# A change to a kernel

A Trainium2 kernel in raw Bass. Each change is traced through the code before it is run; then its result is given, and at the end why.

## The inputs

From the reference program:

~~~python
D_MODEL = 1024
BATCH = 1
SEQ = 512
DEPTH = 2
GRID_W = 64
CTX_LEN = 256
BRANCH_W = D_MODEL // 2
N_BRANCH = 3
M_HEADS = 4
M_DV = BRANCH_W // M_HEADS
M_DQK = M_DV // 2
M_CHUNK = 128
M_INIT = -1e30
POOL_GROUPS = 4
POOL_GC = BRANCH_W // POOL_GROUPS
POOL_WINDOWS = (2, 4, 8, 16)
NA_HEADS = 8
NA_DH = BRANCH_W // NA_HEADS
NA_KH = 8
NA_KW = 16
N_EXPERTS = 16
EXPERT_FF = D_MODEL
EC_FACTOR = 2
ROPE_BASE = 10000.0
RMS_EPS = 1e-6
N_MOD = 6
SPLIT_SIZES = (M_HEADS * M_DQK, M_HEADS * M_DQK, M_HEADS * M_DV, M_HEADS * M_DV, 4 * M_HEADS,
               POOL_GROUPS * POOL_GC, NA_HEADS * NA_DH, NA_HEADS * NA_DH, NA_HEADS * NA_DH,
               N_BRANCH * D_MODEL)
PROJ_W = sum(SPLIT_SIZES)
kernel_name = 'hybrid_mlstm_pool_natten_ecmoe_dit'
_drawn_inputs = setup_inputs
def setup_inputs(seed: int = 0) -> dict:
    key = jax.random.key(seed)
    ks = jax.random.split(key, 20)
    f32 = jnp.float32
    def nrm(k, shape, scale):
        return jax.random.normal(k, shape, f32) * scale
    D = D_MODEL
    lin = jnp.linspace(3.0, 6.0, M_HEADS, dtype=f32)
    gb_base = jnp.zeros((4, M_HEADS), f32).at[1].set(lin).at[3].set(lin)
    return {
        'x': nrm(ks[0], (BATCH, SEQ, D), 1.0),
        'c': nrm(ks[1], (BATCH, D), 1.0),
        'ctx': nrm(ks[2], (BATCH, CTX_LEN, D), 1.0),
        'c_ctx': nrm(ks[3], (D,), 1.0),
        'norm_gain': 1.0 + nrm(ks[4], (DEPTH, 4, D), 0.05),
        'ada_w': nrm(ks[5], (DEPTH, D, N_MOD * D), 0.5 * D ** -0.5),
        'ada_b': nrm(ks[6], (DEPTH, N_MOD * D), 0.02),
        'w_in': nrm(ks[7], (DEPTH, D, PROJ_W), D ** -0.5),
        'mlstm_gate_bias': gb_base[None] + nrm(ks[8], (DEPTH, 4, M_HEADS), 0.1),
        'pool_w': nrm(ks[9], (DEPTH, POOL_GROUPS, POOL_GC, POOL_GC), POOL_GC ** -0.5),
        'pool_scale': 1.0 + nrm(ks[10], (DEPTH, BRANCH_W), 0.1),
        'na_rpb': nrm(ks[11], (DEPTH, NA_HEADS, 2 * NA_KH - 1, 2 * NA_KW - 1), 0.1),
        'w_branch': nrm(ks[12], (DEPTH, N_BRANCH, BRANCH_W, D), BRANCH_W ** -0.5),
        'w_out': nrm(ks[13], (DEPTH, D, D), D ** -0.5),
        'router_w': nrm(ks[14], (DEPTH, D, N_EXPERTS), D ** -0.5),
        'w_gate': nrm(ks[15], (DEPTH, N_EXPERTS, D, EXPERT_FF), D ** -0.5),
        'w_up': nrm(ks[16], (DEPTH, N_EXPERTS, D, EXPERT_FF), D ** -0.5),
        'w_down': nrm(ks[17], (DEPTH, N_EXPERTS, EXPERT_FF, D), EXPERT_FF ** -0.5),
    }
def setup_inputs(seed=0):
    import zlib
    import numpy as np
    out = dict(_drawn_inputs(seed))
    spreads = {}
    factors = {'na_rpb': 3.789}
    for name, (base, spread) in spreads.items():
        noise = np.random.default_rng([zlib.crc32(name.encode()), seed]).standard_normal(out[name].shape)
        drawn = base * np.exp(spread * noise) if base else spread * noise
        out[name] = __import__('jax').numpy.asarray(drawn.astype(out[name].dtype))
    for name, factor in factors.items():
        out[name] = (out[name] * factor).astype(out[name].dtype)
    return out
~~~

## The kernel

This version passes the check below. Parts that the changes do not touch are left out, as marked.

~~~python
import concourse.bass as bass
from concourse import mybir
from contextlib import ExitStack
F32 = mybir.dt.float32
F32R = mybir.dt.float32r
U32 = mybir.dt.uint32
ALU = mybir.AluOpType
ACT = mybir.ActivationFunctionType
AX = mybir.AxisListType
D, S, CTX, DEPTH = 1024, 512, 256, 2
TOK = S + CTX
P = 128
KD = D // P
LT, CT = S // P, CTX // P
NT = LT + CT
BW = D // 2
KB = BW // P
MH, DV, DK = 4, 128, 64
NH, DH = 8, 64
GW, ROWS = 64, 8
NB, QC, KC = 4, 16, 32
# ... lines 22 to 31 left out
CW = 1360
# ... lines 33 to 64 left out
def build(nc, A, out):
    ctx = ExitStack()
    with ctx:
        def sb(name, width, dt=F32, parts=P):
            return ctx.enter_context(nc.sbuf_tensor(name, [parts, width], dt))
        made = {}
        def sem(name):
            if name not in made:
                made[name] = ctx.enter_context(nc.semaphore(name))
            return made[name]
# ... lines 75 to 78 left out
        x_raw = sb("x_sb", NT * D)[:, :]
        x_sb = x_raw.rearrange("p (t d) -> p t d", t=NT)
# ... lines 81 to 84 left out
        zone = sb("zone", ZW)
        def rounded(name, width, at_):
            return nc.alloc_sbuf_tensor_at(name, [P, width], F32R, offset=at_)[:, :]
        hi_r = rounded("hi_r", NT * D, zone_at).rearrange("p (k t) -> p k t", k=KD)
        lo_r = rounded("lo_r", NT * D, x_at).rearrange("p (k t) -> p k t", k=KD)
# ... lines 90 to 95 left out
        cst = sb("cst", CW)
# ... lines 97 to 100 left out
        def cut(area, off, pattern=None, width=None, parts=P, **k):
            ap = area[0:parts, off:off + width]
            return ap.rearrange(pattern, **k) if pattern else ap
# ... lines 104 to 121 left out
        mask_d = [cst[:, CMF:CMF + P], cst[:, CMB:CMB + P]]
        at = [0]
        def sm(width, pattern=None, **k):
            o = at[0]
            at[0] += width
            assert at[0] <= 3440
            return cut(small, o, pattern, width, **k)
        NP_ROWS = 100
        stage = [sm(P) for _ in range(DEPTH)]
        pcol = [sm(NP_ROWS) for _ in range(DEPTH)]
# ... lines 132 to 139 stand in the diff
        gbias = sm(16)
        gates = sm(NT * 16)
        def g64(n):
            return [sm(64, "p (r c) -> p r c", r=2) for _ in range(n)]
        lf, ga, gt1, mprev, mlast, amax, ucol, xp2 = g64(8)
        xpa = sm(192, "p (x r c) -> p x r c", x=3, r=2)
        xp0, xp1, xp3 = xpa[:, 0], xpa[:, 1], xpa[:, 2]
        dec2 = sm(24, "p (r c g) -> p r c g", r=2, c=NT)
        amx = sm(1)
        rden, dn = sm(4), sm(4)
        mx8 = sm(8)
        nmx = sm(4)
        mxA, mxS = [sm(16, "p (k s) -> p k s", k=KD) for _ in range(2)]
        rsum = sm(4)
# ... lines 154 to 160 stand in the diff
        qk_tm = cut(zone, 9216, "p (c n) -> p c n", 3072, c=NT)
        hsum = cut(zone, 12288, "p (c n) -> p c n", 3072, c=NT)
        o = Z0
# ... lines 164 to 236 left out
        PS = [ctx.enter_context(nc.psum_tensor(f"ps{i}", [P, 1024], F32)) for i in range(4)]
        def bank(j):
            return PS[j // 2][:, (j % 2) * 512:(j % 2) * 512 + 512]
        v_dram = [dram(f"v_dram{l}", (S, BW)) for l in range(DEPTH)]
        xn_dram = [dram(f"xn_dram{l}", (TOK, D)) for l in range(DEPTH)]
        x_dram = [dram(f"x_dram{l}", (S, D)) for l in range(DEPTH)]
        moe_dram = [dram("moe_dram0", (TOK, D))]
        mod_dram = dram("mod_dram", (2, D, 2))
        g_dram = [dram(f"g_dram{l}", (D, 2)) for l in range(DEPTH)]
        u_dram = [dram(f"u_dram{l}", (64, P)) for l in range(DEPTH)]
        units, filled = {}, [0] * 6
        def add(key, src, slot, pat, **k):
            filled[slot] += 1
            units[key] = (src, slot, filled[slot], pat, k)
# ... lines 251 to 257 stand in the diff
        ADA_STEP = {0: 4, 1: 5, 2: 6, 4: 7, 5: 8, 7: 9, 8: 10, 10: 11}
        O_BANKS = (6, 7, 0, 1, 2, 3)
        KN_ORDER = ((3, 0, 1, 2), (1, 3, 0, 2))
        moe_base = []
        for l in range(DEPTH):
            def nxt(key, src, slot):
                add((l,) + key, src, slot, None)
            def half_cols(name, half):
                c = dict(qk=C_QK, v=C_V, o=C_O, kn=C_KN, qn=C_QN, vn=C_VN, pu=C_PU)[name]
# ... lines 267 to 280 left out
        SPLITS = [(name, half) for name in ("qk", "v", "o", "kn", "qn", "vn", "pu") for half in HALVES.get(name, (0, 1))] \
# ... lines 282 to 294 left out
        def n1_dve(l, what, n):
            return 18 * l + {"rstd": n + n // 2 + 1, "xn": n + n // 2 + 2, "scale": 10, "low": 11 + n}[what]
# ... lines 297 to 310 left out
        def near_rows(l):
            return l > 0
        SETS = [[(0, 0, 64, 2, 0), (1, 64, 32, 4, 512)], [(0, 0, 64, 2, 0)]]
# ... lines 314 to 335 left out
        def _(pe):
            mm, tr = nc.tensor.matmul, nc.tensor.transpose
            def unit(key):
                src, slot, count, _, _ = units[key]
                pe.wait_ge(w_ready(slot), 16 * count)
# ... lines 341 to 343 left out
            def split_unit(l, *key):
                pe.wait_ge(sem("w_lo"), l * NSP + SPLITS.index(key) + 1)
# ... lines 346 to 365 left out
            def ada_columns(l, g, b):
# ... lines 367 to 369 left out
                i.then_inc(sem("ada_T"), 1)
            pe.wait_ge(sem("const_in"), 16)
            pe.wait_ge(sem("ones_set"), 1)
            for l in range(DEPTH):
                ph = NPH * l
                first = l == 0
                if first:
                    pe.wait_ge(sem("stage_in"), 80 * DEPTH)
# ... lines 378 to 381 left out
                def early_columns():
                    for t in range(NT):
                        if t % 2:
                            pe.wait_ge(sem("n1_dve"), n1_dve(l, "xn", t))
                        else:
                            pe.wait_ge(sem("n1_xn"), l * 3 + t // 2 + 1)
                        for k in range(3):
                            i = tr(PS[k][:, t * P:(t + 1) * P], xn[:, t, k * P:(k + 1) * P], ident)
                            if t == NT - 1:
                                i.then_inc(sem("n1_T"), 1)
# ... lines 392 to 395 left out
                ada_columns(l, 0, 7)
                if not first:
                    early_columns()
# ... lines 399 to 407 stand in the diff
                def to_columns(tag, tiles):
                    for k in range(KD):
                        if k == 0:
                            pe.wait_ge(sem(f"{tag}_xn"), l * NT + tiles)
                        if k >= 4:
                            pe.wait_ge(sem(f"{tag}_colL"), l * KD + k - 3)
                            if tiles > LT:
                                pe.wait_ge(sem(f"{tag}_colC"), l * KD + k - 3)
                        for t in range(tiles):
                            i = tr(PS[k % 4][:, t * P:(t + 1) * P], xn[:, t, k * P:(k + 1) * P], ident)
# ... lines 418 to 463 left out
                for u, name in enumerate(("qk", "v")):
                    banks = (QK_BANKS, V_BANKS)[u]
                    for half in range(2):
                        w = split_unit(l, name, half)
                        for t in range(NT):
                            if u and half == 0 and t:
# ... lines 470 to 478 stand in the diff
                            for k in range(4):
                                i = rows3(bank(banks[t]), 4 * half + k, k, t, w, half == 0 and k == 0, half == 1 and k == 3)
# ... lines 481 to 484 left out
                            if slot == 6:
                                select_gates()
                            if slot == 9:
# ... lines 488 to 670 left out
                for t in range(NT):
                    if t in (2, 3):
                        pe.wait_ge(sem("ada_read"), 3 * l + t)
# ... lines 674 to 742 left out
                def gain_rows(which, b):
                    for s in range(2):
# ... lines 745 to 747 left out
                        i.then_inc(sem(f"grow{which}"), 1)
# ... lines 749 to 804 left out
                def in_half(s, gi):
                    w = slot_ap(s).rearrange("p (k n) -> p k n", k=4)
                    _, c0, M, G, _ = SETS[l][gi]
# ... lines 808 to 813 left out
                def out_half(s, gi):
                    w = slot_ap(s).rearrange("p (k n) -> p k n", k=4)
                    _, _, M, G, _ = SETS[l][gi]
# ... lines 817 to 886 left out
        def _(act):
            A_ = nc.scalar.activation
            n_link = [0]
            def link(ins):
                n_link[0] += 1
                ins.then_inc(sem("act_link"), 1)
                act.wait_ge(sem("act_link"), n_link[0])
            def split(l, h):
                _, slot, count, _, _ = units[(l,) + SPLITS[h]]
                act.wait_ge(w_ready(slot), 16 * count)
                A_(unit_hi(slot, ring_r), unit_lo(slot), ACT.Copy).then_inc(sem("w_hi"), 1)
# ... lines 898 to 903 stand in the diff
                def root(tag, tiles):
                    A_(ssx[:, 0:tiles], ssx[:, 0:tiles], ACT.Sqrt, bias=epsc, scale=1.0 / D).then_inc(sem(f"{tag}_ss"), 1)
                if first:
                    act.wait_ge(sem("pcol"), 1)
                    A_(csil[:, :, 0:2], pcol[0][:, 0:16].rearrange("p (s k) -> p k s", s=2), ACT.Silu)\
                        .then_inc(sem("csil"), 1)
                def row_root(t):
                    link(A_(junk, x_sb[:, t, :], ACT.Square, accum_out=ssx[:, t:t + 1]))
                    A_(ssx[:, t:t + 1], ssx[:, t:t + 1], ACT.Sqrt, bias=epsc, scale=1.0 / D).then_inc(sem("n1_ss"), 1)
                def row_scaled(t):
                    act.wait_ge(sem("n1_dve"), n1_dve(l, "rstd", t))
                    A_(xn[:, t, :], x_sb[:, t, :], ACT.Copy, scale=rstd[:, t:t + 1]).then_inc(sem("n1_xn"), 1)
                if first:
                    act.wait_ge(sem("x_in"), 32)
# ... lines 918 to 923 left out
                else:
                    for t in range(NT + 1):
                        if t < NT:
                            act.wait_ge(sem(f"moe_in{t}"), 16)
                            link(A_(junk, xn[:, t, :], ACT.Square, accum_out=ss[:, t:t + 1]))
                            A_(ss[:, t:t + 1], ss[:, t:t + 1], ACT.Sqrt, bias=epsc, scale=1.0 / D).then_inc(sem("n3_ss"), 1)
# ... lines 930 to 937 left out
                def norm_cols(tag, tiles, dst, which):
                    if tag == "n2":
                        act.wait_ge(sem("n2_rstd"), l + 1)
                        for t in range(0, tiles, 2):
                            A_(xn[:, t, :], x_sb[:, t, :], ACT.Copy, scale=rstd[:, t:t + 1]).then_inc(sem("n2_xn"), 1)
                    else:
# ... lines 944 to 956 stand in the diff
                def u_load(u):
                    r, c = outs[u]
                    st = (FW, BWD)[r].index(c)
                    src = u_dram[l][32 * r + 4 * st:32 * r + 4 * st + 4, :].rearrange("(o h) t -> o (h t)", o=1)
                    act.dma_start(U[u % 3], src.to_broadcast([P, 512])).then_inc(sem(f"U_in{u % 3}"), 16)
                outs = scan_outputs(l)
                for t in range(NT):
                    act.wait_ge(sem("proj"), l * PER["proj"] + t + 1)
                    A_(qk_tm[:, t, 0:256], bank(QK_BANKS[t])[:, 0:256], ACT.Copy, scale=DK ** -0.5)
                    A_(qk_tm[:, t, 256:512], bank(QK_BANKS[t])[:, 256:512], ACT.Copy).then_inc(sem("proj_out"), 1)
                    if t == 0:
                        act.wait_ge(sem("gate_dve"), gate_dve(l, "fabs"))
                        link(A_(gt1[:, :, 0:24], gt1[:, :, 0:24], ACT.Exp, scale=-1.0))
                        A_(gt1[:, :, 0:24], gt1[:, :, 0:24], ACT.Ln, bias=1.0).then_inc(sem("softp"), 1)
# ... lines 971 to 980 left out
                def turned(j):
# ... lines 982 to 985 left out
                    A_(kT[:, :, c * P:(c + 1) * P], b4[:, 2:4, :], ACT.Copy).then_inc(sem("qkT"), 1)
                def decays(u):
# ... lines 988 to 990 left out
                    for h in range(MH):
                        i = A_(U[u % 3][:, h * P:(h + 1) * P], U[u % 3][:, h * P:(h + 1) * P], ACT.Exp,
                               bias=ga[:, r, 4 * st + h:4 * st + h + 1])
# ... lines 994 to 1015 left out
                for n in range(12):
                    r, c = n % 2, (FW, BWD)[n % 2][n // 2]
                    if c < nt(l):
# ... lines 1019 to 1025 left out
                        for h in range(MH):
                            x0 = 129 * (h // 2)
                            i = A_(qcs[u % 2][:, h, :], bank(2 + h % 2)[:, x0:x0 + 129], ACT.Copy,
                                   scale=xp0[:, r, 4 * (n // 2) + h:4 * (n // 2) + h + 1])
# ... lines 1030 to 1044 left out
                A_(hss[:, 0:4 * nt(l)], hss[:, 0:4 * nt(l)], ACT.Sqrt, bias=epsc, scale=1.0 / DV).then_inc(sem("hroot"), 1)
# ... lines 1046 to 1063 left out
                for f in KN_ORDER[l]:
                    act.wait_ge(sem("np"), l * PER["np"] + g + 1)
                    A_(knT[:, f, :], PS[f][:, 0:TOK], ACT.Copy).then_inc(sem("np_out"), 1)
# ... lines 1067 to 1090 left out
                def rows_B(grp):
# ... lines 1092 to 1094 left out
                    A_(rowB[grp % 2], bank(6 + grp % 2)[:, 256:512], ACT.Copy).then_inc(sem("a_B"), 1)
# ... lines 1096 to 1098 left out
                for t in range(NT):
# ... lines 1100 to 1102 left out
                    A_(vstage[t % 2] if t < LT else vctx[:, t - LT, :], bank(VN_BANKS[t]), ACT.Copy).then_inc(sem("np_out"), 1)
# ... lines 1104 to 1106 left out
                for n in range(len(steps)):
# ... lines 1108 to 1113 left out
                    A_(prT[n % 2][0][:, lo:512], bank(4)[:, lo:512], ACT.Copy).then_inc(sem("a_pT0"), 1)
# ... lines 1115 to 1130 left out
                def branch_hi(b, k):
                    A_(br_hi(b)[:, k, 0:TW(l)], brT[:, b, k, 0:TW(l)], ACT.Copy).then_inc(sem("br_hi"), 1)
                def split_branch(q):
                    act.wait_ge(sem(f"mg_in{q % 2}"), 16 * (6 * l + q // 2 + 1))
                    A_(branch_w(q, True, ring_r), branch_w(q, False), ACT.Copy).then_inc(sem("w_hi"), 1)
# ... lines 1136 to 1138 left out
                for n in range(3 * KD):
# ... lines 1140 to 1148 left out
                    A_(sg[f % 2][:, 0:TW(l)], PS[(f % 2) * 2 + 1][:, 0:TW(l)], ACT.Sigmoid).then_inc(sem("mg_sg"), 1)
                    if bi < 2 and 1 <= f <= KB:
                        branch_hi(bi + 1, f - 1)
                    if n in (19, 21):
                        act.wait_ge(sem("x_back"), l * PER["x_back"] + 32)
                        A_(wo_hi(0, n // 21), wo_lo(0, n // 21, False), ACT.Copy).then_inc(sem("br_hi"), 1)
                def wout_hi(h):
                    act.wait_ge(w_ready(1), 16 * units[l, "wout", 1][2])
                    A_(wo_hi(1, h), wo_lo(1, h, False), ACT.Copy).then_inc(sem("br_hi"), 1)
                wout_hi(0)
                phase_end(act, ph + 1)
                def put_rows(which, b):
                    for s in range(2):
                        act.wait_ge(sem(f"grow{which}"), 2 * l + s + 1)
                        i = A_(grow[:, s, :], PS[b + s][:, :], ACT.Copy)
                    i.then_inc(sem(f"growS{which}"), 1)
                for t in range(nt(l)):
                    A_(hi_r[:, :, t * P:(t + 1) * P], acc[:, :, t * P:(t + 1) * P], ACT.Copy).then_inc(sem("h_hi"), 1)
                    if t == 1:
                        wout_hi(1)
                for t in range(nt(l) + 1):
                    if t < nt(l):
                        act.wait_ge(sem("y"), l * PER["y"] + t + 1)
                        link(A_(yjunk, PS[2 + t % 2][:, :], ACT.Square, accum_out=ss[:, t:t + 1]))
                        A_(ss[:, t:t + 1], ss[:, t:t + 1], ACT.Sqrt, bias=epsc, scale=1.0 / D).then_inc(sem("yss"), 1)
# ... lines 1174 to 1180 left out
                A_(part[:, 0:TW(l)], PS[1][:, 0:TW(l)], ACT.Copy).then_inc(sem("part"), 1)
# ... lines 1182 to 1187 left out
                with act.Fori(0, NE) as e:
# ... lines 1189 to 1199 left out
                    A_(hidL.rearrange("p b g m -> p (b g m)"), bank(6), ACT.Copy).then_inc(sem("hidL"), 1)
# ... lines 1201 to 1209 left out
                if not first:
                    for t in range(LT):
                        act.wait_ge(sem("oh_add"), 4 * NE + t + 3)
                        link(A_(junk, xn[:, t, :], ACT.Square, accum_out=ss[:, t:t + 1]))
                        A_(ss[:, t:t + 1], ss[:, t:t + 1], ACT.Sqrt, bias=epsc, scale=1.0 / D).then_inc(sem("n3_ss"), 1)
        @block.vector
        def _(dve):
            V = nc.vector
            n_link = [0]
            def link(ins):
                n_link[0] += 1
                ins.then_inc(sem("dve_link"), 1)
                dve.wait_ge(sem("dve_link"), n_link[0])
            def ada_cols(l, g, b):
                dve.wait_ge(sem("ada_T"), 3 * l + g + 1)
                src = bank(b).rearrange("p (u q m) -> p u q m", u=4, q=4)[:, :, :, 0:2]
                V.tensor_tensor(modc[l][:, 16 * g:16 * g + 16, :].rearrange("p (u q) s -> p u q s", u=4), src,
                                pcol[l][:, 48 + 16 * g:64 + 16 * g].rearrange("p (u q) -> p u q", u=4)
                                .unsqueeze(3).to_broadcast([P, 4, 4, 2]), ALU.add).then_inc(sem("ada_read"), 1)
# ... lines 1229 to 1237 stand in the diff
                                     gcol[:, 2 * i + 1, :].unsqueeze(2).to_broadcast([P, 8, 2]), ALU.mult))
            def add_experts(l, t):
                dve.wait_ge(sem("n3_ss"), l * PER["n3_ss"] + t + 1)
                link(V.reciprocal(rstd[:, t:t + 1], ss[:, t:t + 1]))
                link(V.scalar_tensor_tensor(xn[:, t, :], xn[:, t, :], rstd[:, t:t + 1], grow[:, t // LT, :],
                                            ALU.mult, ALU.mult))
                V.tensor_tensor(x_sb[:, t, :], x_sb[:, t, :], xn[:, t, :], ALU.add).then_inc(sem("x_tile"), 1)
# ... lines 1245 to 1252 left out
            dve.wait_ge(sem("const_in"), 16)
            for l in range(DEPTH):
                ph = NPH * l
                first = l == 0
                if first:
# ... lines 1258 to 1263 stand in the diff
                    V.reciprocal(rstd[:, t:t + 1], ssx[:, t:t + 1]).then_inc(sem("n1_dve"), 1)
                    dve.wait_ge(sem("n1_dve"), n1_dve(l, "rstd", t))
                    if t % 2:
                        V.tensor_scalar(xn[:, t, :], x_sb[:, t, :], rstd[:, t:t + 1], None, ALU.mult).then_inc(sem("n1_dve"), 1)
# ... lines 1268 to 1270 left out
                else:
                    dve.wait_ge(sem("growS1"), l)
                    for t in range(NT):
                        add_experts(l - 1, t)
                        if t:
# ... lines 1276 to 1282 stand in the diff
                        dve.wait_ge(sem("n2_ss"), l + 1)
                        link(V.reciprocal(rstd[:, 0:tiles], ssx[:, 0:tiles]))
                        dve.sem_inc(sem("n2_rstd"), 1)
                        for t in range(1, tiles, 2):
                            V.tensor_scalar(xn[:, t, :], x_sb[:, t, :], rstd[:, t:t + 1], None, ALU.mult)\
                                .then_inc(sem("n2_xn"), 1)
# ... lines 1289 to 1305 stand in the diff
                V.memset(mprev[:, :, 0:4], NEG)
                dve.wait_ge(sem("gate_pe"), gate_pe(l, "gsel"))
                dve.wait_ge(sem("gw_in"), 48 * (l + 1))
                b7 = bank(7)
                g4 = gates.rearrange("p (r c x) -> p r c x", r=2, c=NT)
                link(V.tensor_tensor(g4, b7[:, 0:96].rearrange("p (r c x) -> p r c x", r=2, c=NT),
                                     gbias.rearrange("p (r x) -> p r x", r=2).unsqueeze(2).to_broadcast([P, 2, NT, 8]), ALU.add))
# ... lines 1313 to 1321 left out
                V.tensor_tensor(lf[:, :, 0:24], lf[:, :, 0:24], gt1[:, :, 0:24], ALU.subtract).then_inc(sem("gate_dve"), 1)
# ... lines 1323 to 1351 left out
                for t in range(LT):
                    dve.wait_ge(sem("proj_out"), l * PER["proj_out"] + t + 1)
                    qk = qk_tm[:, t, :].rearrange("p (h d) -> p h d", d=DK)
# ... lines 1355 to 1365 left out
                    V.tensor_tensor(qk_tm[:, t, :], t_rope[0], t_rope[1], ALU.add).then_inc(sem("rope"), 1)
# ... lines 1367 to 1431 left out
                def fin(grp):
                    kind, hg, b, _ = steps[grp * 2]
                    dve.wait_ge(sem("a_B"), l * PER["a_B"] + grp + 1)
                    src, mul = bank(6 + grp % 2)[:, 0:256], rowB[grp % 2]
                    if kind == "L":
                        dst = brT[:, 2, 2 * hg:2 * hg + 2, 0:S].rearrange("p f (r b q) -> p f r b q", r=ROWS, b=NB)[:, :, :, b, ::-1]
                        src, mul = [x.rearrange("p (f r q) -> p f r q", f=2, r=ROWS) for x in (src, mul)]
                    else:
                        dst = brT[:, 2, 2 * hg:2 * hg + 2, S + b * P:S + (b + 1) * P]
                        src, mul = [x.rearrange("p (f q) -> p f q", f=2) for x in (src, mul)]
                    V.tensor_tensor(dst, src, mul, ALU.mult).then_inc(sem("a_fin"), 1)
# ... lines 1443 to 1488 left out
                for n, gi in enumerate(POOL_ORDER):
                    w = WINDOWS[gi]
                    dve.wait_ge(sem("pu"), l * PER["pu"] + n + 1)
                    src, dst, step = pu, pA, 1
                    while step < w:
                        link(V.tensor_tensor(dst[:, gi, 0:PADW + 1 - 2 * step], src[:, gi, 0:PADW + 1 - 2 * step],
                                             src[:, gi, step:PADW + 1 - step], ALU.add))
                        src, dst, step = dst, (pB, pA)[dst is pB], 2 * step
# ... lines 1497 to 1513 left out
                for n in range(3 * KD):
                    bi, f = n // KD, n % KD
                    dve.wait_ge(sem("mg_sg"), l * PER["mg_sg"] + n + 1)
                    dst = sg[f % 2] if bi else acc[:, f]
                    V.tensor_tensor(dst[:, 0:TW(l)], sg[f % 2][:, 0:TW(l)], PS[(f % 2) * 2][:, 0:TW(l)],
                                    ALU.mult).then_inc(sem("mg_free"), 1)
# ... lines 1520 to 1523 left out
                for t in range(nt(l)):
                    dve.wait_ge(sem("h_hi"), l * PER["h_hi"] + KD + t + 1)
                    V.tensor_tensor(acc_r[:, :, t * P:(t + 1) * P], acc[:, :, t * P:(t + 1) * P],
                                    hi_r[:, :, t * P:(t + 1) * P].bitcast(F32), ALU.subtract).then_inc(sem("br_lo"), 1)
# ... lines 1528 to 1533 left out
                for t in range(nt(l)):
# ... lines 1535 to 1538 left out
                    V.tensor_tensor(x_sb[:, t, :], x_sb[:, t, :], ytmp[t % 2], ALU.add).then_inc(sem("y_free"), 1)
# ... lines 1540 to 1585 left out
                for s, c0, M, _, _ in SETS[l]:
                    i = V.tensor_scalar(idx_f[c0:c0 + M, :], bank(1)[c0:c0 + M, NE * s:NE * s + NE], float(S * s), None, ALU.add)
# ... lines 1588 to 1590 left out
                for g in range(len(SETS[l])):
                    V.tensor_copy(gval[:, g, :], bank(1)[:, 32 + 48 * g:48 + 48 * g])
                    i = V.tensor_copy(sidx[:, g, :] if first else idxf, bank(1)[:, 96 + 48 * g:112 + 48 * g])
# ... lines 1594 to 1600 stand in the diff
                        V.tensor_tensor(xeT[:, :, c0:c0 + cw], ps[:, :, c0:c0 + cw],
                                        eA[:, :, s:s + 1].to_broadcast([P, KD, cw]), ALU.mult)
                    dve.drain()
                    for s, c0, cw in [(0, 0, 64)] + ([(1, 64, 32)] if first else []):
                        i = V.tensor_tensor(xeT[:, :, c0:c0 + cw], xeT[:, :, c0:c0 + cw],
                                            eS[:, :, s:s + 1].to_broadcast([P, KD, cw]), ALU.add)
# ... lines 1607 to 1629 left out
                with dve.Fori(0, NE) as e:
# ... lines 1631 to 1649 left out
                    V.tensor_tensor(hidm[:, 0:512], gsil[:, 0:512], bank(3), ALU.mult).then_inc(sem("hid"), 1)
# ... lines 1651 to 1669 left out
        def _(pool):
            G = nc.gpsimd
            def split(l, h, parts=1):
                slot = units[(l,) + SPLITS[h]][1]
                if h < 2:
                    pool.wait_ge(w_ready(slot), 16 * units[(l,) + SPLITS[h]][2])
                    G.tensor_copy(unit_hi(slot, ring_r), unit_lo(slot)).then_inc(sem("p_hi"), 1)
# ... lines 1677 to 1684 left out
            pool.wait_ge(sem("const_in"), 16)
            for l in range(DEPTH):
# ... lines 1687 to 1700 left out
                def weighted(n):
# ... lines 1702 to 1704 left out
                    G.tensor_tensor(vws[n % 2], v_ext[:, (FW, BWD)[r][st]], xp1[:, r, 4 * st:4 * st + 4].unsqueeze(2)
                                    .to_broadcast([P, MH, 129]), ALU.mult).then_inc(sem("m_vw"), 1)
# ... lines 1707 to 1748 left out
                pool.dma_start(pw, A["pool_w"][l].rearrange("g p n -> p g n")).then_inc(sem("pw_in"), 16)
# ... lines 1750 to 1754 left out
                for n in range(3 * KD):
# ... lines 1756 to 1759 left out
                    if bi:
                        pool.wait_ge(sem("mg_free"), l * PER["mg_free"] + n + 1)
                        G.tensor_tensor(acc[:, f, 0:TW(l)], acc[:, f, 0:TW(l)], sg[f % 2][:, 0:TW(l)], ALU.add)\
                            .then_inc(sem("mg_added"), 1)
                    if n in (19, 21):
                        h = n // 21
                        pool.wait_ge(sem("br_hi"), l * PER["br_hi"] + 13 + h)
                        G.tensor_tensor(wo_lo(0, h), wo_lo(0, h, False), wo_hi(0, h).bitcast(F32), ALU.subtract)\
# ... lines 1768 to 1774 stand in the diff
                        pool.dma_start(dst.rearrange("p (h k) s -> p h (k s)", h=2),
                                       mod_dram[i].rearrange("(h p k) s -> p h (k s)", h=2, p=P)).then_inc(sem("mod_in"), 16)
                phase_end(pool, ph + 2)
# ... lines 1778 to 1793 left out
                with pool.Fori(0, NE) as e:
# ... lines 1795 to 1797 left out
                    if first:
# ... lines 1799 to 1801 left out
                        for g, (_, _, M, parts, c) in enumerate(SETS[l]):
                            W = D // parts
                            G.indirect_dma_start(moe_dram[l][0:TW(l), :].rearrange("t (j n) -> (t j) n", n=W),
                                                 bass.IndirectOffsetOnAxis(ap=iprev[:, g:g + 1], axis=0),
                                                 ytm[:, c:c + W], None, compute_op=ALU.add).then_inc(sem("y_added"), 16)
# ... lines 1807 to 1811 left out
        def _(sp):
            last = [None] * 6
            def load(key):
                src, slot, count, _, _ = units[key]
                if last[slot]:
                    sp.wait_ge(sem(last[slot][0]), last[slot][1])
                nk = src.shape[1]
# ... lines 1819 to 1833 stand in the diff
                        src = A["rpb"]
                        src = bass.AP(src.tensor, src.offset + (l * NH + hg * 4) * 15 * RPW + (7 - r) * RPW,
                                      [[1, QC], [15 * RPW, 4], [1, 496]])
                        sp.dma_start(tab[hg][r * QC:(r + 1) * QC, :, 0:496], src).then_inc(sem("tab_in"), 16)
                def load_values(grp):
# ... lines 1839 to 1841 left out
                    rows = v_dram[l].rearrange("(j c) n -> j c n", c=GW)
                    for j in range(ROWS):
                        sp.dma_start(vw[grp % 2][(j % 4) * KC:(j % 4 + 1) * KC, j // 4, :],
                                     rows[j, KSTART[b]:KSTART[b] + KC, :]).then_inc(sem(f"vw_in{grp % 2}"), 16)
# ... lines 1846 to 1850 left out
                def load_vectors():
                    sp.wait_ge(sem("pads_set"), 1)
                    sp.dma_start(gw[:, :, 0:16], w_in[l][:, C_G:C_G + 16].rearrange("(k p) n -> p k n", p=P)).then_inc(sem("gw_in"), 16)
# ... lines 1854 to 1862 stand in the diff
                    if key[1:] == ("pu", 1):
                        for i in range(2):
                            sp.wait_ge(sem(f"v_out{i}"), 32 * l + 32)
# ... lines 1866 to 1871 stand in the diff
                        for t in range(NT if l == 0 else 0):
                            sp.dma_start(moe_dram[l][t * P:(t + 1) * P, :], A["zeros"]).then_inc(sem("zero_out"), 16)
# ... lines 1874 to 1897 left out
                sp.dma_start(grow_y.rearrange("p d s -> p (d s)"), g_dram[l].rearrange("d s -> (d s)").unsqueeze(0).to_broadcast([P, 2 * D])).then_inc(sem("x_back"), 16)
                for s, t0, t1 in [(0, 0, LT), (1, LT, NT)][:len(streams(l))]:
                    src = (A["x"][0], A["ctx"][0])[s] if l == 0 else x_dram[l]
                    sp.dma_start(x_sb[:, t0:t1, :], src.rearrange("(t p) d -> p t d", p=P)).then_inc(sem("x_back"), 16)
# ... lines 1902 to 1917 left out
                if near_rows(l):
                    sp.wait_ge(sem("phase"), 4 * (NPH * l + 3))
                    sp.dma_start(iota, A["iota"]).then_inc(sem("iota_in"), 16)
# ... lines 1921 to 1923 left out
                        sp.sem_inc(sem("sp_turn"), 1)
                        expert_unit(e, s)
# ... lines 1926 to 1939 stand in the diff
                sp.wait_ge(sem("x_tile"), (DEPTH - 1) * PER["x_tile"] + t + 1)
                sp.dma_start(out[0, t * P:(t + 1) * P, :], x_sb[:, t, :]).then_inc(sem("out"), 16)
            sp.wait_ge(sem("out"), 16 * LT)
_INS = ["x", "c", "ctx", "c_ctx", "norm_gain", "ada_w", "ada_b", "w_in", "mlstm_gate_bias", "pool_w", "pool_scale",
# ... lines 1944 to 1962 left out
~~~

## The check

Each version is built for the chip and then run in the instruction-level simulator with its race detector on. The run must end, and the outputs must be finite and agree with the reference within bounds. A version can fail by a data race, a semaphore race, a deadlock, NaN or inf, wrong values, a read of memory that it has not written, or a refusal by the build. The simulator fills memory that was never written with NaN and refuses most reads of bytes that still belong to an earlier tile.

## Change 1, to the kernel above

~~~diff
--- before.py
+++ after.py
@@ -132,8 +132,9 @@
         csil = sm(KD * 32, "p (k m) -> p k m", k=KD)
         modc = [sm(96, "p (m s) -> p m s", m=48) for _ in range(DEPTH)]
         cA = [sm(16, "p (k s) -> p k s", k=KD) for _ in range(2)]
-        cS = [sm(16, "p (k s) -> p k s", k=KD) for _ in range(2)]
         cG = [sm(16, "p (k s) -> p k s", k=KD) for _ in range(2)]
+        def cS(l, i):
+            return modc[l][:, 24 * i:24 * i + 8, :]
         ss, ssx, rstd = sm(NT), sm(NT), sm(NT)
         gw = sm(KD * 32, "p (k n) -> p k n", k=KD)
         rw = sm(KD * 32, "p (k n) -> p k n", k=KD)
@@ -154,7 +155,6 @@
         rrec = sm(4)
         hss, hrr = sm(4 * NT), sm(4 * NT)
         epsc = sm(1)
-        hF = cut(zone, 18432, "p (k t) -> p k t", 6144, k=KD)
         part = cut(zone, 28976, None, TOK)
         brT = cut(zone, 6144, "p (b k t) -> p b k t", 9216, b=3, k=KB)
         Z0 = 15360
@@ -251,7 +251,7 @@
         w_in, ada, wbr, wout = A["w_in"], A["ada_w"], A["w_branch"], A["w_out"]
         def kn512(w, c):
             return w[:, c:c + 512].rearrange("(k p) n -> p k n", p=P)
-        ORDER = ((("ada", 0), 0), (("ada", 1), 1), (("ada", 2), 2), (("ada", 3), 0), (("qk", 0), 1), (("qk", 1), 2), (("v", 0), 0),
+        ORDER = ((("ada", 0), 0), (("ada", 1), 1), (("ada", 2), 2), (("ada", 3), 3), (("qk", 0), 1), (("qk", 1), 2), (("v", 0), 0),
                  (("v", 1), 1), (("ada", 4), 2), (("ada", 5), 0), (("ada", 6), 1), (("ada", 7), 2), (("ada", 8), 0), (("o", 0), 1),
                  (("ada", 9), 2), (("ada", 10), 0), (("ada", 11), 2), (("o", 1), 0), (("kn", 1), 2), (("kn", 0), 1), (("qn", 0), 0),
                  (("qn", 1), 2), (("vn", 0), 1), (("vn", 1), 0), (("pu", 0), 2), (("pu", 1), 0))
@@ -399,9 +399,8 @@
                 for k in range(3, KD):
                     if k == 3:
                         pe.wait_ge(sem("ada_read"), 3 * l + 1)
-                    else:
-                        for x in ("n1_colL", "n1_colC"):
-                            pe.wait_ge(sem(x), l * KD + k - 3)
+                    if k >= 4:
+                        pe.wait_ge(sem("n1_dve"), n1_dve(l, "low", k - 4))
                     for t in range(NT):
                         i = tr(PS[k % 4][:, t * P:(t + 1) * P], xn[:, t, k * P:(k + 1) * P], ident)
                     i.then_inc(sem("n1_T"), 1)
@@ -470,9 +469,7 @@
                                 pe.wait_ge(sem("proj_out"), l * PER["proj_out"] + t)
                             slot = 12 * u + 6 * half + t
                             if slot < 6 and slot % 2 == 0:
-                                for x in ("n1_colL", "n1_colC"):
-                                    pe.wait_ge(sem(x), l * KD + 5 + slot // 2)
-                                pe.wait_ge(sem("n1_dve"), n1_dve(l, "low", 3))
+                                pe.wait_ge(sem("n1_dve"), n1_dve(l, "low", 4 + slot // 2))
                             if slot == 6:
                                 pe.wait_ge(sem("n1_dve"), n1_dve(l, "low", KD - 1))
                                 gate_weights()
@@ -898,6 +895,15 @@
             def ada_rows(l, g, b):
                 act.wait_ge(sem("ada_done"), 12 * l + 4 * g + 4)
                 A_(modr[g], bank(b).rearrange("p (u n) -> p u n", u=4), ACT.Copy).then_inc(sem("ada_rows"), 1)
+            act.dma_start(cst[:, :], A["tables"]).then_inc(sem("const_in"), 16)
+            for l in range(DEPTH):
+                rows = ((0, 8, A["c"][0].rearrange("(k p) -> k p", p=P)),
+                        (8, 16, A["c_ctx"].rearrange("(k p) -> k p", p=P)),
+                        (16, 48, A["norm_gain"][l].rearrange("g (k p) -> (g k) p", p=P)),
+                        (48, 96, A["ada_b"][l].rearrange("(k p) -> k p", p=P)),
+                        (96, 100, A["pool_scale"][l].rearrange("(k p) -> k p", p=P)))
+                for r0, r1, src in rows:
+                    act.dma_start(stage[l][r0:r1, :], src).then_inc(sem("stage_in"), 16)
             for l in range(DEPTH):
                 ph = NPH * l
                 first = l == 0
@@ -944,13 +950,13 @@
                         act.wait_ge(sem("n1_dve"), n1_dve(l, "scale", 0))
                     for k in range(KD):
                         act.wait_ge(sem(f"{tag}_T"), l * KD + k + 1)
-                        A_(dst[:, k, 0:S], PS[k % 4][:, 0:S], ACT.Identity, bias=cS[which][:, k, 0:1],
-                           scale=cA[which][:, k, 0:1]).then_inc(sem(f"{tag}_colL"), 1)
-                        if tag == "n1":
+                        A_(PS[k % 4][:, 0:S] if dst is None else dst[:, k, 0:S], PS[k % 4][:, 0:S], ACT.Identity,
+                           bias=cS(l, which)[:, k, 0:1], scale=cA[which][:, k, 0:1]).then_inc(sem(f"{tag}_colL"), 1)
+                        if dst is None:
                             act.wait_ge(sem("n1_colL"), l * KD + k + 1)
                             act.wait_ge(sem("n1_colC"), l * KD + k + 1)
-                            A_(hi_r[:, k, :], hF[:, k, :], ACT.Copy).then_inc(sem("h_hi"), 1)
-                norm_cols("n1", NT, hF, 0)
+                            A_(hi_r[:, k, :], PS[k % 4][:, 0:TOK], ACT.Copy).then_inc(sem("h_hi"), 1)
+                norm_cols("n1", NT, None, 0)
                 split(l, 2)
                 act.wait_ge(sem("narrow"), 2 * l + 1)
                 A_(part, PS[3][:, 0:TOK], ACT.Copy).then_inc(sem("part"), 1)
@@ -1229,9 +1235,16 @@
                 dve.wait_ge(sem("ada_read"), 3 * l + g + 1)
             def in_scale(l, i):
                 gcol = pcol[l][:, 16:48].rearrange("p (g k) -> p g k", g=4)
-                V.tensor_copy(cS[i], modc[l][:, 24 * i:24 * i + 8, :])
-                link(V.tensor_scalar(cA[i], modc[l][:, 24 * i + 8:24 * i + 16, :], 1.0, None, ALU.add))
-                link(V.tensor_tensor(cA[i], cA[i], gcol[:, 2 * i, :].unsqueeze(2).to_broadcast([P, 8, 2]), ALU.mult))
+                link(V.tensor_tensor(cA[i], modc[l][:, 24 * i + 8:24 * i + 16, :],
+                                     gcol[:, 2 * i, :].unsqueeze(2).to_broadcast([P, 8, 2]), ALU.mult))
+            def first_scale(l, b):
+                dve.wait_ge(sem("ada_T"), 3 * l + 1)
+                gcol = pcol[l][:, 16:48].rearrange("p (g k) -> p g k", g=4)
+                src = bank(b).rearrange("p (u q m) -> p u q m", u=4, q=4)[:, :, :, 0:2]
+                link(V.tensor_tensor(src[:, 2:4], src[:, 2:4], pcol[l][:, 56:64].rearrange("p (u q) -> p u q", u=2)
+                                     .unsqueeze(3).to_broadcast([P, 2, 4, 2]), ALU.add))
+                link(V.tensor_tensor(cA[0].rearrange("p (u q) s -> p u q s", u=2), src[:, 2:4],
+                                     gcol[:, 0, :].rearrange("p (u q) -> p u q", u=2).unsqueeze(3).to_broadcast([P, 2, 4, 2]), ALU.mult))
             def out_gain(l, i):
                 gcol = pcol[l][:, 16:48].rearrange("p (g k) -> p g k", g=4)
                 link(V.tensor_tensor(cG[i], modc[l][:, 24 * i + 16:24 * i + 24, :],
@@ -1258,6 +1271,9 @@
                     dve.wait_ge(sem("stage_T"), 1)
                     for j in range(DEPTH):
                         link(V.tensor_copy(pcol[j], bank(0)[:, j * P:j * P + NP_ROWS]))
+                        for i in range(2):
+                            scale_b = pcol[j][:, 56 + 24 * i:64 + 24 * i]
+                            link(V.tensor_scalar(scale_b, scale_b, 1.0, None, ALU.add))
                     dve.sem_inc(sem("pcol"), 1)
                 def row_scaled(t):
                     dve.wait_ge(sem("n1_ss"), l * NT + t + 1)
@@ -1276,7 +1292,7 @@
                             row_scaled(t - 1)
                     row_scaled(NT - 1)
                 ada_cols(l, 0, 7)
-                in_scale(l, 0)
+                first_scale(l, 7)
                 dve.sem_inc(sem("n1_dve"), 1)
                 def norm_cols(tag, tiles, dst, which):
                     if tag == "n2":
@@ -1289,17 +1305,18 @@
                     if tiles > LT:
                         for k in range(KD):
                             dve.wait_ge(sem(f"{tag}_T"), l * KD + k + 1)
-                            V.tensor_scalar(dst[:, k, S:TOK], PS[k % 4][:, S:TOK], cA[which][:, k, 1:2],
-                                            cS[which][:, k, 1:2], ALU.mult, ALU.add).then_inc(sem(f"{tag}_colC"), 1)
+                            V.tensor_scalar(PS[k % 4][:, S:TOK] if dst is None else dst[:, k, S:TOK], PS[k % 4][:, S:TOK],
+                                            cA[which][:, k, 1:2], cS(l, which)[:, k, 1:2], ALU.mult, ALU.add)\
+                                .then_inc(sem(f"{tag}_colC"), 1)
                             if tag == "n1" and k:
                                 low_parts(k - 1)
                 def low_parts(k):
                     dve.wait_ge(sem("h_hi"), l * PER["h_hi"] + k + 1)
                     if k == 0 and not first:
                         dve.wait_ge(sem("x_out"), 16)
-                    V.tensor_tensor(lo_r[:, k, :], hF[:, k, :], hi_r[:, k, :].bitcast(F32), ALU.subtract)\
+                    V.tensor_tensor(lo_r[:, k, :], PS[k % 4][:, 0:TOK], hi_r[:, k, :].bitcast(F32), ALU.subtract)\
                         .then_inc(sem("n1_dve"), 1)
-                norm_cols("n1", NT, hF, 0)
+                norm_cols("n1", NT, None, 0)
                 low_parts(KD - 1)
                 V.memset(v_ext[:, :, :, DV:DV + 1], 1.0)
                 V.memset(Cst, 0.0)
@@ -1594,7 +1611,7 @@
                 link(i)
                 link(V.tensor_copy(icur[0:ns, :], gidx[0:ns, 0:1]))
                 phase_end(dve, ph + 3)
-                eA, eS = (mxA, mxS) if near_rows(l) else (cA[1], cS[1])
+                eA, eS = (mxA, mxS) if near_rows(l) else (cA[1], cS(l, 1))
                 def modulate(tag_e):
                     ps = PS[0][:, :].rearrange("p (k c) -> p k c", k=KD)
                     for s, c0, cw in [(0, 0, 64)] + ([(1, 64, 32)] if first else []):
@@ -1768,7 +1785,7 @@
                             .then_inc(sem("m_vw"), 1)
                 phase_end(pool, ph + 1)
                 if near_rows(l):
-                    for i, src in enumerate((cA[1], cS[1])):
+                    for i, src in enumerate((cA[1], cS(l, 1))):
                         pool.dma_start(mod_dram[i].rearrange("(k p) s -> p k s", p=P), src).then_inc(sem("mod_out"), 16)
                     pool.wait_ge(sem("mod_out"), 32)
                     for i, dst in enumerate((mxA, mxS)):
@@ -1819,15 +1836,6 @@
                 dst = slot_ap(slot)[:, 0:nk * src.shape[2]]
                 sp.dma_start(dst.rearrange("p (k n) -> p k n", k=nk), src).then_inc(w_ready(slot), 16)
                 last[slot] = released[key]
-            sp.dma_start(cst[:, :], A["tables"]).then_inc(sem("const_in"), 16)
-            for l in range(DEPTH):
-                rows = ((0, 8, A["c"][0].rearrange("(k p) -> k p", p=P)),
-                        (8, 16, A["c_ctx"].rearrange("(k p) -> k p", p=P)),
-                        (16, 48, A["norm_gain"][l].rearrange("g (k p) -> (g k) p", p=P)),
-                        (48, 96, A["ada_b"][l].rearrange("(k p) -> k p", p=P)),
-                        (96, 100, A["pool_scale"][l].rearrange("(k p) -> k p", p=P)))
-                for r0, r1, src in rows:
-                    sp.dma_start(stage[l][r0:r1, :], src).then_inc(sem("stage_in"), 16)
             for l in range(DEPTH):
                 def load_tables(hg):
                     for r in range(ROWS):
@@ -1854,9 +1862,6 @@
                     sp.dma_start(rw[:, :, 0:NE], A["router_w"][l].rearrange("(k p) n -> p k n", p=P)).then_inc(sem("gw_in"), 16)
                     sp.dma_start(gbias, A["mlstm_gate_bias"][l].rearrange("(o g) h -> o (g h)", o=1).to_broadcast([P, 16]))\
                         .then_inc(sem("gw_in"), 16)
-                if l == 0:
-                    sp.dma_start(x_sb[:, 0:LT, :], A["x"][0].rearrange("(t p) d -> p t d", p=P)).then_inc(sem("x_in"), 16)
-                    sp.dma_start(x_sb[:, LT:NT, :], A["ctx"][0].rearrange("(t p) d -> p t d", p=P)).then_inc(sem("x_in"), 16)
                 def early(k_):
                     return k_[0] > 0 and k_[1] == "ada" and k_[3] < 4
                 for key in [k_ for k_ in units if k_[0] == l and k_[1] not in ("bg", "wout") and not early(k_)]:
@@ -1866,6 +1871,9 @@
                         load_values(0)
                         load_values(1)
                     load(key)
+                    if key == (0, "ada", 0, 0):
+                        sp.dma_start(x_sb[:, 0:LT, :], A["x"][0].rearrange("(t p) d -> p t d", p=P)).then_inc(sem("x_in"), 16)
+                        sp.dma_start(x_sb[:, LT:NT, :], A["ctx"][0].rearrange("(t p) d -> p t d", p=P)).then_inc(sem("x_in"), 16)
                     if key[1:] == ("qk", 0):
                         load_vectors()
                     if key[1:] == ("vn", 0):
@@ -1926,14 +1934,13 @@
                 for s in range(6):
                     last[s] = ("unit_done", l * PER["unit_done"] + 6 * NE - 5 + s)
                 if l + 1 < DEPTH:
-                    for j in range(3):
+                    for j in range(4):
                         load((l + 1, "ada", l + 1, j))
                 if l == 0:
                     sp.wait_ge(sem("y_added"), 16 * len(SETS[l]) * NE)
                     for t in range(nt(l)):
                         sp.dma_start(xn[:, t, :], moe_dram[l][t * P:(t + 1) * P, :]).then_inc(sem(f"moe_in{t}"), 16)
                 if l + 1 < DEPTH:
-                    load((l + 1, "ada", l + 1, 3))
                     sp.wait_ge(sem("x_tile"), l * PER["x_tile"] + NT)
                     sp.dma_start(x_dram[l + 1].rearrange("(t p) d -> p t d", p=P), x_sb[:, 0:LT, :]).then_inc(sem("x_out"), 16)
             for t in range(LT):
~~~

### Trace

1. Hunks in order.
- 132: `cS` tiles become a view `modc[l][:, 24*i:24*i+8, :]`. 154: `hF` is removed.
- 251: unit ("ada", 3) moves from slot 0 to slot 3.
- 399 and 470: PE waits on `n1_colL`/`n1_colC` become waits on `n1_dve` "low".
- 898: the ACT queue takes the `cst` and `stage` loads; 1819 removes them from SP.
- 944: n1 results stay in `PS[k % 4]`, and `hi_r` is copied from there.
- 1229: `in_scale` drops its add of 1.0; `first_scale` reads and writes `bank(7)`. 1258: 1.0 is added into `pcol` 56:64 and 80:88.
- 1276: `ada_cols(l, 0, 7)` is followed by `first_scale(l, 7)`.
- 1289: DVE n1 columns and `low_parts` use PSUM. 1594 and 1768: users of `cS(l, 1)`.
- 1854/1866: the x and ctx loads follow the first ada unit. 1926: four ada units are prefetched.

2. Does the folded 1.0 reach the right columns? `ada_cols` adds `pcol[:, 48+16g : 64+16g]` to `modc` 16g to 16g+15. `pcol` 56:64 pairs with `modc` 8:16, and 80:88 with 32:40, the two scale blocks for i = 0 and 1. The gain blocks 16:24 and 40:48 pair with 64:72 and 88:96, which are untouched. The norm gains at 16:48 are untouched. Each add is linked before `sem_inc(sem("pcol"), 1)`. The values agree with the removed +1.0.

3. Is `cS(l, i)` written before it is read? i = 0 gives `modc` 0:8, from group 0. `ada_cols(l, 0, 7)` ends by waiting on `ada_read`, and n1_dve "scale" = 18l + 10 is raised later; ACT waits on it. i = 1 gives 24:32, from group 1, while `cA[1]` needs 32:40 from group 2. The printed groups write disjoint ranges. As a DMA source the slice is [P, 8, 2], the shape of the old tile. This closes.

4. Do the n1 buffers rotate safely? For l = 0, "low" n is n1_dve = 11 + n. PE at k = 4 waits for 11, low(0). DVE runs columns k = 0, then columns k = 1, then low(0). These need only T(0), T(1) and `h_hi` 1, and PE supplies T(0) to T(3) without waiting for any low part, so there is no cycle. At k = 7 PE waits for 14, low(3), before writing `PS[3]`. low(k-4) reads all of `PS[(k-4) % 4][:, 0:768]` after ACT's copy raised `h_hi`, so it covers both ACT accesses and the DVE column write.

5. Do ACT and DVE meet in a bank during this rotation? For k, ACT writes `PS[k%4][:, 0:512]` (bank 2(k%4)) and DVE writes columns 512:768 (the next bank). ACT's full-width copy waits for `n1_colL` and `n1_colC` at l*8 + k + 1; `low_parts(k)` waits for `h_hi`. Meanwhile DVE may be on k + 1, another PS tile. All writes are fp32, which the Trainium skill's PSUM page allows. `low_parts` has one PSUM input and one SBUF input, so it keeps the one-PSUM-input rule. This closes.

6. Projection: slot 0 waits for low(4), slot 2 for low(5), slot 4 for low(6). The removed counts were 5 + slot//2, meaning k = 4 + slot//2, so the same tiles are freed. low(4) implies lo and hi parts 0 to 3, which `rows3` reads in half 0. Slot 6 still waits for low(7).

7. What does `first_scale` touch? `bank(7)` is `PS[3][:, 512:1024]`. With u = 4, q = 4, m = 32, `src[:, 2:4]` is bank columns 256 + 128u' + 32q + {0, 1}, with u' = 0, 1 and q = 0 to 3. The first op reads and writes those elements; the second reads them into `cA[0]`. Arithmetic: raw scale + (bias + 1), times gain. The values are right if nothing disturbs the bank.

8. What holds PE off bank 7 meanwhile? DVE order is `ada_cols(l, 0, 7)`, whose tensor_tensor carries `.then_inc(sem("ada_read"), 1)`, then the wait on `ada_read`, then the two `first_scale` ops, then `dve.sem_inc(sem("n1_dve"), 1)`. PE at k = 3 runs `pe.wait_ge(sem("ada_read"), 3 * l + 1)` and nothing else before `tr(PS[k % 4][:, t * P:(t + 1) * P], ...)`. For l = 0 the value 1 arrives when the `modc` write completes, before either `first_scale` op starts.

9. Addresses for k = 3: t = 0 to 3 write `PS[3]` columns 0:512, bank 6. t = 4 writes 512:640 and t = 5 writes 640:768, which are bank 7 columns 0:256. `first_scale` uses columns 256 and up. The bytes are disjoint, so no value is overwritten by the transposes.

10. Does disjointness of bytes close it? The Trainium skill's PSUM page says that a TensorE write and a VectorE read or write in one bank and quadrant at once collide even at disjoint columns, and that guarding has to go by bank × quadrant. Both sides span all four quadrants. In the old code `in_scale` read only `modc` after `ada_read`, so `ada_read` marked the last access to bank 7. Now it does not.

11. Does another edge order them? The `n1_dve` "scale" increment follows `first_scale`, but PE first waits for n1_dve ≥ 11 at k = 4, after the k = 3 transposes. In layer 1 `early_columns` waits at most for "xn" of tile 5, raised before `ada_cols`. `first_scale` waits on `ada_T`, already met, which gives no order against later PE writes. Four bank-6 transposes precede the t = 4 one, so the accesses may well miss each other in time, but that is a likelihood and not a semaphore.

12. Other places. `stage_in` totals 5 × 16 × 2 = 160 = 80 * DEPTH, unchanged on the ACT queue; `const_in` still reaches 16. `x_in` still reaches 32 from two DMAs behind an unblocked first ada load. Prefetch j = 0 to 3 waits `last[s]` on `unit_done`, which the experts raise without needing that load. The addresses of slot 3 and the `released` table are left out, so its overlap with other areas cannot be decided. `hF` has no remaining printed user.

13. Weighing: the folded bias, the `cS` view and the PSUM rotation hold. The first fault met is in layer 0: `first_scale` reads and writes bank 7 with no order against the k = 3, t = 4 and 5 transposes released by `ada_read`. A detector that goes by bank should report it as a PSUM conflict. The remaining doubt is that the bytes are disjoint and the timing may keep the accesses apart. The forecast is a data race.

Verdict before the run: it fails with a data race (chance of passing: 27 in 100).

### Result

The version failed with a data race.

~~~text
PsumBankConflict: PSUM bank conflict (core 0): DVE READ(ps3) and the earlier PE WRITE(ps3) both use PSUM bank 7, partitions 0-31, and nothing orders them: the earlier instruction is PE instruction #158 and engine DVE is only synchronized with PE instructions through #152.
Prior Instruction I-231 :  PE Matmult out=[dt.float32@ps3_set+640:[[1024, 128], [1, 128]]] in=[dt.float32@cst_set:[[1360, 128], [1, 128]], dt.float32@zone_set+17792:[[29744, 128], [1, 128]]] start_tensor_calc=True stop_tensor_calc=True is_transpose=True tile_size=(128, 128) tile_position=(0, 0)  update:S[n1_T]++1
Current Instruction I-10520 : DVE TensorTensor wait:S[ada_T]>=1 out=[dt.float32@ps3_set+768:[[1024, 128], [32, 8], [1, 2]]] in=[dt.float32@ps3_set+768:[[1024, 128], [32, 8], [1, 2]], dt.float32@small_set+312:[[3440, 128], [1, 8], [0, 2]]] op=AluOpType.add  update:S[dve_link]++1
~~~

## Trying a fix

Steps 8 to 11 found this: PE #158 is the t = 5 transpose at ps3+640; the DVE add of `first_scale` starts at ps3+768, also bank 7, synchronized only through #152. PE must wait for "scale", raised after both linked operations, in both layers; `ada_read` is too early.

~~~diff
--- before.py
+++ after.py
@@ -399,5 +399,5 @@
                 for k in range(3, KD):
                     if k == 3:
-                        pe.wait_ge(sem("ada_read"), 3 * l + 1)
+                        pe.wait_ge(sem("n1_dve"), n1_dve(l, "scale", 0))
                     if k >= 4:
                         pe.wait_ge(sem("n1_dve"), n1_dve(l, "low", k - 4))
~~~

The wait for 18l + 10 ends after both accesses of `first_scale` to bank 7. DVE reaches it from `ada_T` and the xn tiles, none of which needs the k = 3 transposes, so no cycle appears, and the later low counts follow the counted increments. The new wait also covers `ada_read`. The remaining risk is a hidden fault in the left-out layout or release of slot 3, or in zone reuse after `hF`; the odds remain favourable. Chance of passing: 80 in 100.

The patched version passed the check.

The run confirms that waiting for "scale" orders both `first_scale` operations before the k = 3 transposes, though it was not run on a chip. The patch cures the fault and leaves every part of the change in place. It gives up the overlap of `first_scale` with the t = 0 to 3 transposes, which write bank 6 and did not need the wait. No other printed place needs mending.

## Why change 1 failed

The deciding rule is the one on the Trainium skill's PSUM page: TensorE and VectorE must be kept apart by bank × quadrant, disjoint columns included. On a chip an overlap in time raises `PSUM_COLLISION` and can corrupt reads or drop VectorE writes; whether these two would overlap in time there, the run in the simulator does not show. Before the change `in_scale` worked on `modc` in SBUF, so `ada_read` marked DVE's last access to bank 7 before those transposes.

The trace in hindsight. The forecast of a data race was right, and steps 8 to 11, which decide it, hold.

The result settles the doubt in step 13: disjoint bytes do not save it. The patched version keeps slot 3, the folded 1.0, the `cS` view and the PSUM rotation, and it passes, so the check finds no fault there. The doubt in step 12 about slot 3, and the one in the forecast of the try, rested on left-out lines.

To carry over. When a change adds a PSUM access after the semaphore that used to mark an engine's last use of a bank, check what every wait on that semaphore releases: any other engine's access in the same bank and quadrant, disjoint columns included, needs an order against the new access.
